# Rescheduling the HGRN head pipeline in mixer_ab: deeper stagger, a fourth state tile, paired spatial-mix banks, re-homed staging tiles and a later value projection

A Trainium2 kernel in Tile, reviewed for correctness before it was run.

## The reference

~~~python
import jax, jax.numpy as jnp
from jax import lax
import numpy as np
D_MODEL = 2048
BATCH = 1
SEQ = 256
DEPTH = 2
A_WIDTH = D_MODEL // 2
A_HEADS = 8
A_HEAD_DIM = A_WIDTH // A_HEADS
GMLP_CHUNK = 128
B_WIDTH = D_MODEL // 2
B_HEAD_DIM = 128
B_HEADS = B_WIDTH // B_HEAD_DIM
HGRN_CHUNK = 64
C_HEAD_DIM = 128
C_HEADS = D_MODEL // C_HEAD_DIM
ATTN_BLOCK = 128
FFN_HIDDEN = ((8 * D_MODEL // 3 + 255) // 256) * 256
CONV_WIDTH = 3
RMS_EPS = 1e-6
N_AB = (DEPTH + 1) // 2
N_C = DEPTH // 2
AB_IN = 2 * A_WIDTH + 4 * B_WIDTH
C_IN = 4 * D_MODEL + C_HEADS
kernel_name = "hybrid_gmlp_hgrn2_fox_convffn"
def rms_norm(x, gain):
    xf = x.astype(jnp.float32)
    y = xf * lax.rsqrt(jnp.mean(xf * xf, axis=-1, keepdims=True) + RMS_EPS)
    return (y * gain.astype(jnp.float32)).astype(x.dtype)
def hgrn2(q, f_logit, i, g, lower_bound, o_gain):
    bsz, seq, _ = q.shape
    dt = q.dtype
    f32 = jnp.float32
    shp = (bsz, seq, B_HEADS, B_HEAD_DIM)
    fl = f_logit.astype(f32).reshape(shp)
    lb = lower_bound.astype(f32).reshape(B_HEADS, B_HEAD_DIM)
    log_f = jnp.logaddexp(jnp.log(lb), jnp.log1p(-lb) + jax.nn.log_sigmoid(fl))
    k = (1.0 - lb) * jax.nn.sigmoid(-fl)
    nc = seq // HGRN_CHUNK
    def chunks(t):
        return t.reshape(bsz, nc, HGRN_CHUNK, B_HEADS, -1).transpose(1, 0, 3, 2, 4)
    qc = chunks(q.astype(f32).reshape(shp))
    kc = chunks(k)
    vc = chunks(i.astype(f32).reshape(shp))
    lfc = chunks(log_f)
    mask = jnp.tril(jnp.ones((HGRN_CHUNK, HGRN_CHUNK), dtype=bool))
    def step(state, xs):
        q_c, k_c, v_c, lf_c = xs
        G = jnp.cumsum(lf_c, axis=2)
        o_inter = jnp.einsum('bhtk,bhkv->bhtv', q_c * jnp.exp(G), state)
        diff = G[:, :, :, None, :] - G[:, :, None, :, :]
        decay = jnp.exp(jnp.where(mask[:, :, None], diff, -jnp.inf))
        scores = jnp.einsum('bhtk,bhtsk,bhsk->bhts', q_c, decay, k_c)
        o_intra = jnp.einsum('bhts,bhsv->bhtv', scores, v_c)
        G_end = G[:, :, -1:, :]
        new_state = (jnp.exp(G_end[:, :, 0, :])[..., None] * state
                     + jnp.einsum('bhsk,bhsv->bhkv', k_c * jnp.exp(G_end - G), v_c))
        return new_state, o_inter + o_intra
    s0 = jnp.zeros((bsz, B_HEADS, B_HEAD_DIM, B_HEAD_DIM), f32)
    _, o = lax.scan(step, s0, (qc, kc, vc, lfc))
    o = o.transpose(1, 0, 3, 2, 4).reshape(shp)
    o = rms_norm(o, o_gain) * jax.nn.silu(g.astype(f32).reshape(shp))
    return o.reshape(bsz, seq, B_WIDTH).astype(dt)
def mixer_ab(h, w_in, sp_w, sp_b, v_gain, lower_bound, o_gain, w_out):
    bsz, seq, _ = h.shape
    cuts = [A_WIDTH, 2 * A_WIDTH, 2 * A_WIDTH + B_WIDTH,
            2 * A_WIDTH + 2 * B_WIDTH, 2 * A_WIDTH + 3 * B_WIDTH]
    u, v, q, f, i, g = jnp.split(h @ w_in, cuts, axis=-1)
    u = jax.nn.gelu(u, approximate=False)
    v = jax.nn.gelu(v, approximate=False)
    v = rms_norm(v.reshape(bsz, seq, A_HEADS, A_HEAD_DIM), v_gain.reshape(A_HEADS, A_HEAD_DIM))
    v = v.reshape(bsz, seq // GMLP_CHUNK, GMLP_CHUNK, A_HEADS, A_HEAD_DIM)
    w_causal = sp_w * jnp.tril(jnp.ones((GMLP_CHUNK, GMLP_CHUNK), sp_w.dtype))
    mixed = jnp.einsum('hts,bcshd->bcthd', w_causal, v) + sp_b.T[:, :, None]
    y_a = u * mixed.reshape(bsz, seq, A_WIDTH)
    y_b = hgrn2(q, f, i, g, lower_bound, o_gain)
    return jnp.concatenate([y_a, y_b], axis=-1) @ w_out
def mixer_c(h, w_in, b_f, q_gain, k_gain, w_out):
    bsz, seq, _ = h.shape
    shp = (bsz, seq, C_HEADS, C_HEAD_DIM)
    q, k, v, g, f = jnp.split(h @ w_in, [D_MODEL, 2 * D_MODEL, 3 * D_MODEL, 4 * D_MODEL], axis=-1)
    q = rms_norm(q.reshape(shp), q_gain)
    k = rms_norm(k.reshape(shp), k_gain)
    v = v.reshape(shp)
    log_f = jax.nn.log_sigmoid(f.astype(jnp.float32) + b_f.astype(jnp.float32))
    c = jnp.cumsum(log_f, axis=1).transpose(0, 2, 1)
    scale = C_HEAD_DIM ** -0.5
    outs = []
    for blk in range(seq // ATTN_BLOCK):
        lo, hi = blk * ATTN_BLOCK, (blk + 1) * ATTN_BLOCK
        s = jnp.einsum('bthd,bshd->bhts', q[:, lo:hi], k[:, :hi]).astype(jnp.float32) * scale
        s = s + c[:, :, lo:hi, None] - c[:, :, None, :hi]
        causal = (lo + jnp.arange(ATTN_BLOCK))[:, None] >= jnp.arange(hi)[None, :]
        p = jax.nn.softmax(jnp.where(causal, s, -jnp.inf), axis=-1).astype(v.dtype)
        outs.append(jnp.einsum('bhts,bshd->bthd', p, v[:, :hi]))
    o = jnp.concatenate(outs, axis=1).reshape(bsz, seq, D_MODEL) * jax.nn.sigmoid(g)
    return o @ w_out
def conv_ffn(h, w_up, conv_w, conv_b, w_down):
    seq = h.shape[1]
    z = h @ w_up
    zp = jnp.pad(z, ((0, 0), (CONV_WIDTH - 1, 0), (0, 0)))
    z = sum(conv_w[j] * zp[:, j:j + seq] for j in range(CONV_WIDTH)) + conv_b
    a, b = jnp.split(z, 2, axis=-1)
    return (jax.nn.silu(a) * b) @ w_down
def setup_inputs(seed: int = 0) -> dict:
    key = jax.random.key(seed)
    ks = jax.random.split(key, 20)
    f32 = jnp.float32
    def dense(k, shape, fan_in):
        return jax.random.normal(k, shape, f32) * (fan_in ** -0.5)
    def gain(k, shape):
        return 1.0 + 0.02 * jax.random.normal(k, shape, f32)
    def small(k, shape, s=0.02):
        return s * jax.random.normal(k, shape, f32)
    return {
        "x": jax.random.normal(ks[0], (BATCH, SEQ, D_MODEL), f32),
        "mix_norm": gain(ks[1], (DEPTH, D_MODEL)),
        "ab_w_in": dense(ks[2], (N_AB, D_MODEL, AB_IN), D_MODEL),
        "ab_sp_w": dense(ks[3], (N_AB, A_HEADS, GMLP_CHUNK, GMLP_CHUNK), GMLP_CHUNK),
        "ab_sp_b": small(ks[4], (N_AB, A_HEADS, GMLP_CHUNK)),
        "ab_v_norm": gain(ks[5], (N_AB, A_WIDTH)),
        "hgrn_gamma": small(ks[6], (DEPTH + 1, B_WIDTH)),
        "hgrn_o_norm": gain(ks[7], (N_AB, B_HEAD_DIM)),
        "ab_w_out": dense(ks[8], (N_AB, A_WIDTH + B_WIDTH, D_MODEL), A_WIDTH + B_WIDTH),
        "c_w_in": dense(ks[9], (N_C, D_MODEL, C_IN), D_MODEL),
        "c_b_f": small(ks[10], (N_C, C_HEADS), 0.1),
        "c_q_norm": gain(ks[11], (N_C, C_HEAD_DIM)),
        "c_k_norm": gain(ks[12], (N_C, C_HEAD_DIM)),
        "c_w_out": dense(ks[13], (N_C, D_MODEL, D_MODEL), D_MODEL),
        "ffn_norm": gain(ks[14], (DEPTH, D_MODEL)),
        "ffn_w_up": dense(ks[15], (DEPTH, D_MODEL, 2 * FFN_HIDDEN), D_MODEL),
        "ffn_conv_w": dense(ks[16], (DEPTH, CONV_WIDTH, 2 * FFN_HIDDEN), CONV_WIDTH),
        "ffn_conv_b": small(ks[17], (DEPTH, 2 * FFN_HIDDEN)),
        "ffn_w_down": dense(ks[18], (DEPTH, FFN_HIDDEN, D_MODEL), FFN_HIDDEN),
    }
def reference(x, mix_norm, ab_w_in, ab_sp_w, ab_sp_b, ab_v_norm, hgrn_gamma, hgrn_o_norm,
              ab_w_out, c_w_in, c_b_f, c_q_norm, c_k_norm, c_w_out, ffn_norm, ffn_w_up,
              ffn_conv_w, ffn_conv_b, ffn_w_down):
    lb_table = jnp.cumsum(jax.nn.softmax(hgrn_gamma.astype(jnp.float32), axis=0), axis=0)
    for l in range(DEPTH):
        j = l // 2
        h = rms_norm(x, mix_norm[l])
        if l % 2 == 0:
            h = mixer_ab(h, ab_w_in[j], ab_sp_w[j], ab_sp_b[j], ab_v_norm[j],
                         lb_table[l], hgrn_o_norm[j], ab_w_out[j])
        else:
            h = mixer_c(h, c_w_in[j], c_b_f[j], c_q_norm[j], c_k_norm[j], c_w_out[j])
        x = x + h
        h = rms_norm(x, ffn_norm[l])
        x = x + conv_ffn(h, ffn_w_up[l], ffn_conv_w[l], ffn_conv_b[l], ffn_w_down[l])
    return x
_drawn_inputs = setup_inputs
def setup_inputs(seed=0):
    import zlib
    import numpy as np
    out = dict(_drawn_inputs(seed))
    spreads = {}
    factors = {'ab_sp_b': 5.729,
     'ab_v_norm': 7.688,
     'hgrn_gamma': 8.0,
     'hgrn_o_norm': 5.718,
     'c_b_f': 5.06,
     'c_q_norm': 8.0,
     'c_k_norm': 8.0,
     'ffn_norm': 2.862,
     'ffn_conv_b': 3.042}
    for name, (base, spread) in spreads.items():
        noise = np.random.default_rng([zlib.crc32(name.encode()), seed]).standard_normal(out[name].shape)
        drawn = base * np.exp(spread * noise) if base else spread * noise
        out[name] = __import__('jax').numpy.asarray(drawn.astype(out[name].dtype))
    for name, factor in factors.items():
        out[name] = (out[name] * factor).astype(out[name].dtype)
    return out
~~~

## The kernel before

This version passed the check below.

Parts that the change does not touch are left out, as marked.

~~~python
import math
from contextlib import ExitStack
import concourse.bass as bass
import concourse.tile as tile
from concourse import mybir
from concourse._compat import with_exitstack
F32 = mybir.dt.float32
F32R = mybir.dt.float32r
U16 = mybir.dt.uint16
AF = mybir.ActivationFunctionType
ALU = mybir.AluOpType
AX = mybir.AxisListType
P = 128
S = 256
D = 2048
KT = D // P
NH = 8
CH = 16
HID = 5632
HT = HID // P
STEPS = ((3, 1), (3, 1), (3, 2), (2, 0))
BLK = 32
LAG = 6
LOW = 64
WAIT = 4
PACE = 4
EPS = 1e-6
WARM = 8
FETCH = {0: (0, 1), 1: (1, 1), 2: (2, 2), 4: (4, 2), 6: (6, 2), 8: (8, 2), 10: (10, 2), 12: (12, 2), 14: (14, 2)}
LANE = 64
SMALL = 4
LEVELS = (64, 32, 16, 8, 4, 2, 1)
NL = len(LEVELS)
MCOLS = 2 * (NL + 1) * P
C_MIX, C_FFN, C_GAM = 0, 32, 64
C_ON, C_VN, C_QN, C_KN, C_BF = 88, 89, 97, 98, 99
C_CW = 100
C_CB = C_CW + 2 * 3 * 2 * HT
NPP = C_CB + 2 * 2 * HT
K_ID, K_TRI, K_CM, K_REV = 0, 128, 256, 384
NK = K_REV + P
LNEXP = "natural_log_exp_and_others"
TABLE = {AF.Ln: LNEXP, AF.Exp: LNEXP, AF.Sigmoid: "sigmoid_and_others",
         AF.Gelu: "gelu_and_others", AF.Silu: "silu_and_others"}
@with_exitstack
def tile_trunk(ctx: ExitStack, tc: tile.TileContext, x, pp_d, cst_d, mlev_d, msk_d,
               w_v, w_f, w_g, w_i, w_q, w_u, w_abo, w_cf, w_cqkv, w_cg, w_co, w_up, w_dn, spw_d, spb_d, out):
    nc = tc.nc
    V, SC, PE = nc.vector, nc.scalar, nc.tensor
    cp = ctx.enter_context(tc.tile_pool(name="cp", bufs=1))
    wp = ctx.enter_context(tc.tile_pool(name="wp", bufs=4))
    apool = ctx.enter_context(tc.tile_pool(name="ap", bufs=KT))
    tp = ctx.enter_context(tc.tile_pool(name="tp", bufs=2))
    pm = ctx.enter_context(tc.tile_pool(name="pm", bufs=4, space=bass.MemoryType.PSUM))
# ... lines 55 to 60 left out
    for c0, n in ((0, 1), (1, 1), (2, 2), (4, 2), (6, 2), (8, 4), (12, 4)):
        t = cp.tile([P, n, S], F32, tag=f"x{c0}", name=f"x{c0}")
# ... lines 63 to 65 left out
    pp = cp.tile([P, -(-NPP // LANE) * LANE], F32, tag="pp", name="pp")
    cst = cp.tile([P, NK], F32, tag="cst", name="cst")
    ones = cp.tile([P, P], F32, tag="ones", name="ones")
    one1 = cp.tile([P, LANE], F32, tag="one1", name="one1")[:, 0:1]
# ... lines 70 to 75 left out
    def act(out_, in_, func, **kw):
        name = TABLE.get(func)
        if name is not None and name != epoch["set"]:
            ld = SC.preload_act_table_set(name)
            for o in epoch["ops"]:
                tc.add_manual_dep(ld.ins, o.ins.name, order, reason="table order")
            epoch.update(set=name, load=ld, ops=[ld])
        r = SC.activation(out_, in_, func, **kw)
        if name is not None:
            tc.add_manual_dep(r.ins, epoch["load"].ins.name, order, reason="table order")
# ... lines 86 to 93 left out
    def bank():
        return psum["pool"].tile([P, 512], F32, tag="px", name=nm("px"), bufs=psum["banks"])
    def banks(stack, n):
        psum.update(pool=stack.enter_context(tc.tile_pool(name=nm("px"), bufs=1, space=bass.MemoryType.PSUM)), banks=n)
# ... lines 98 to 101 left out
    def tick():
        steps[0] += 1
        while queue and len(flight) < depth[0]:
            flight.append(queue.pop(0))
        for g in list(flight):
            if next(g, flight) is flight:
                flight.remove(g)
    depth = [2]
    def start(g):
        if next(g, g) is not g:
            flight.append(g)
    warm = pm.tile([P, 512], F32, tag="pm", name="warm")
    for i in range(WARM):
        PE.matmul(warm[:, 0:P], ones, ones, start=True, stop=True)
    def drain():
        while flight or queue:
            tick()
    deep = {"pool": None, "turn": 0, "dma": None}
    def in_turn(r):
        if deep["dma"] is not None:
            tc.add_manual_dep(r.ins, deep["dma"].ins.name, order, reason="queue order")
        deep["dma"] = r
    def fetch_x(k):
        if k in FETCH:
# ... lines 126 to 128 left out
    def three(n):
        deep["turn"] += 1
        if deep["pool"] is not None and deep["turn"] > 12 and deep["turn"] % 2:
            pool, nw, ns = deep["pool"], 2, 2
        else:
            pool, nw, ns = wp, 4, 3
        w = pool.tile([P, n], F32, tag="w", name=nm("w"), bufs=nw)
        wh = pool.tile([P, n], F32R, tag="wh", name=nm("wh"), bufs=ns)
        wl = pool.tile([P, n], F32R, tag="wl", name=nm("wl"), bufs=ns)
        return w, wh, wl
    def halves(w, wh, wl):
        r = deep["wh"] = SC.activation(wh, w, AF.Copy)
        deep["wl"] = V.tensor_tensor(wl, w, wh.bitcast(F32), ALU.subtract)
        return r
    def weights(src, n, rows=None):
# ... lines 144 to 147 left out
    def project_first(wsrc, norm, then):
        ps = [[pm.tile([P, 512], F32, tag="pm", name=nm("pm")) for _ in range(2)] for _ in range(2)]
# ... lines 150 to 188 left out
        for g in range(2):
            for k in range(KT // 2, KT, 2):
                if g == 0:
                    fetch_x(k)
                    for i in range(2):
                        norm.feed_split(k + i)
                if "hold" in deep:
                    tick()
                w, wh, wl = three(1024)
                in_turn(nc.sync.dma_start(w, wsrc[g][:, k * 512:(k + 2) * 512]))
                r = halves(w, wh, wl)
                if "hold" not in deep:
                    deep["hold"] = r
                    then()
                for T in range(2):
                    piece(k, 2, g, wh, wl, range(2), T)
            yield ps[g]
        deep["dma"] = None
    def project(wsrc, acts, chunks=(8, 8), k0=0, run=2, narrow=False):
        ps = pm.tile([P, 512], F32, tag="pm", name=nm("pm"))
        nk = sum(chunks)
        done = 0
        for c in chunks:
# ... lines 212 to 214 left out
            for k1 in range(0, c, run):
# ... lines 216 to 223 left out
                for k in ks:
                    PE.matmul(ps, wh[:, k * P:(k + 1) * P], acts[done + k],
                              start=done + k == 0, stop=False, skip_group_check=True)
                for k in ks:
                    deep["last"] = PE.matmul(ps[:, S:2 * S], wl[:, k * P:(k + 1) * P], acts[done + k][:, 0:S],
                                             start=False, stop=done + k == nk - 1, skip_group_check=True)
            done += c
        return ps
    def project_tok(wsrc, norm, room=None):
        ps = [pm.tile([P, 512], F32, tag="pm", name=nm("pm")) for _ in range(2)]
        for k in range(0, KT, 2):
# ... lines 235 to 241 left out
            for T in range(2):
                for i in range(2):
# ... lines 244 to 249 left out
                    PE.matmul(ps[T], ah, l, start=False, stop=False)
                    deep["last"] = PE.matmul(ps[T], al, h, start=False, stop=k + i == KT - 1)
        return ps
    def project_four(w4, acts, n, k0=0, ks=None, ps=None, more=False):
        begun = ps is not None
        ps = ps or [pm.tile([P, 512], F32, tag="pm", name=nm("pm")) for _ in range(2)]
        ks = ks or range(0, n, 2)
        for k in ks:
# ... lines 258 to 260 left out
            for T in range(2):
                for i in range(2):
# ... lines 263 to 266 left out
                    PE.matmul(ps[T], ah, l, start=False, stop=False)
                    deep["mm"] = deep["last"] = PE.matmul(ps[T], al, h, start=False,
                                                          stop=not more and k + i == ks[-1] + 1)
        return ps
# ... lines 271 to 280 left out
    def fold(ps):
        t = tp.tile([P, S], F32, tag="ev", name=nm("ev"), bufs=3)
# ... lines 283 to 310 left out
    def held(r, last="wh"):
        tc.add_manual_dep(r.ins, deep[last].ins.name, order, reason="not before")
# ... lines 313 to 322 left out
    def rsq(dst, src, n):
        tag = "sq" if dst.shape[-1] == S else "rm"
        cols = dst.shape[-1] if dst.shape[-1] == S else LANE // math.prod(dst.shape[1:-1])
        m, t = (tp.tile(list(dst.shape[:-1]) + [max(cols, dst.shape[-1])], F32, tag=tag, name=nm(n_))
# ... lines 327 to 336 left out
    class Norm:
        def __init__(self, col, turn=False):
# ... lines 339 to 342 left out
            self.acc = cp.tile([P, S], F32, tag="acc", name=nm("acc"), bufs=2)
            self.n = 0
        def feed_split(self, k, eng=SC):
            a = apool.tile([P, 512], F32R, tag="a", name=nm("a"), bufs=KT)
            split(a, xT[k], pp[:, self.col + k:self.col + k + 1], eng, self.turn)
            self.a[k] = a
        def feed_square(self, k, eng=None):
            if self.n == 0:
                r = SC.activation(self.acc, xT[k], AF.Square)
            else:
                sq = tp.tile([P, S], F32, tag="sq", name=nm("sq"))
                r = SC.activation(sq, xT[k], AF.Square)
            if "mm" not in deep:
                tc.add_manual_dep(r.ins, deep["hold"].ins.name, order, reason="not before")
# ... lines 357 to 362 left out
        def finish_tok(self):
            p2 = bank()
            for T in range(2):
                lhs = self.acc[:, T * P:(T + 1) * P] if not self.turn else view(self.acc, T, (2, P))
                r = PE.matmul(p2[:, 2 * T:2 * T + 2], lhs, ones[:, 0:2], start=True, stop=True)
                if "mm" in deep:
                    tc.add_manual_dep(r.ins, deep["mm"].ins.name, order, reason="not before")
            Rt = cp.tile([P, LANE], F32, tag="Rt", name=nm("Rt"), bufs=2)[:, 0:2]
# ... lines 371 to 374 left out
        def finish(self, tok=False):
            ps = bank()
            PE.matmul(ps[:, 0:S], ones, self.acc, start=True, stop=True)
            R = cp.tile([P, S], F32, tag="R", name=nm("R"), bufs=2)
            rsq(R, ps[:, 0:S], D)
# ... lines 380 to 384 left out
    def add_x(m, ps):
        t = tp.tile([P, S], F32, tag="ev", name=nm("ev"), bufs=3)
# ... lines 387 to 407 left out
    def mixer_ab(norm):
        es = ExitStack()
        hp = es.enter_context(tc.tile_pool(name="hp", bufs=1))
        px = banks(es, 2)
        def quad(n):
            return hp.tile([P, 512], F32R, tag="two", name=nm(n), bufs=2 * NH)
        def keep(n):
            return hp.tile([P, S], F32, tag="mg" if n == "mg" else "lf", name=nm(n), bufs=NH)
        gv, late = [], []
        def finish():
            for k in range(KT):
                norm.feed_square(k)
                if k % 2:
                    yield
            late.extend(norm.finish(tok=True))
        for g, ps in enumerate(project_first(w_v, norm, lambda: queue.append(finish()))):
            v = hp.tile([P, 2, 512], F32, tag="tok", name=nm("gv"), bufs=2)
            gv.append(v)
            if g == 0:
                SC.activation(v[:, 0], ps[0], AF.Copy)
                SC.activation(v[:, 1], ps[1], AF.Copy)
            else:
                drain()
                R, Rt = late
                last = ps
        A = norm.a
        def fetch_late(*args):
            r = SC.dma_start(*args)
            tc.add_manual_dep(r.ins, deep["hold"].ins.name, order, reason="queue order")
        fetch_late(cst, cst_d)
        fetch_late(pp[:, C_FFN:C_CW], pp_d[:, C_FFN:C_CW])
        def wide(n):
            return hp.tile([P, 1024], F32, tag="QK", name=nm(n), bufs=2)
        wt = [wide("wt").rearrange("p (h c) -> p h c", h=NH) for _ in range(2)]
        fetch_late(wt[0], spw_d)
        fetch_late(wt[1], spb_d.partition_broadcast(P))
        fetch_late(pp[:, C_CW:NPP], pp_d[:, C_CW:NPP])
        msk = hp.tile([P, NL * P], U16, tag="msk", name="msk")
        kst = hp.tile([P, NL * P], F32, tag="smk", name="kst", bufs=1)
        fetch_late(kst, msk_d)
        V.tensor_copy(msk, kst)
        V.tensor_tensor(wt[0], wt[0], cst[:, K_TRI:K_TRI + P].unsqueeze(1)
                        .to_broadcast([P, NH, P]), ALU.mult)
        mg = [keep("mg") for _ in range(NH)]
        def mix(h):
            ps = bank()
            for c in range(2):
                d0 = (h % 4) * P
                PE.matmul(ps[:, c * P:(c + 1) * P], gv[h // 4][:, c, d0:d0 + P], wt[0][:, h],
                          start=True, stop=True)
            V.scalar_tensor_tensor(mg[h].rearrange("p (c t) -> p c t", c=2),
                                   ps[:, 0:S].rearrange("p (c t) -> p c t", c=2),
                                   pp[:, C_VN + h:C_VN + h + 1],
                                   wt[1][:, h].unsqueeze(1).to_broadcast([P, 2, P]),
                                   ALU.mult, ALU.add)
        ss = hp.tile([P, LANE], F32, tag="ss", name="ss")
        def mixes():
            for g in (1, 0):
                yield
                for T in range(2):
                    held(act(gv[g][:, T], last[T] if g else gv[0][:, T], AF.Gelu, scale=Rt[:, T:T + 1]))
            for g in (1, 0):
                for T in range(2):
                    i = (2 * g + T) * 4
                    j = hp.tile([P, 512], F32, tag="smk", name=nm("junk"), bufs=1)
                    held(V.tensor_tensor(j, gv[g][:, T], gv[g][:, T], ALU.mult), "wl")
                    V.tensor_reduce(ss[:, i:i + 4], j.rearrange("p (h d) -> p h d", d=P), AX.X, ALU.add)
                    yield
            yield
            rsq(ss[:, 0:2 * NH], ss[:, 0:2 * NH], P)
            bound()
            for g in range(2):
                yield
                for T in range(2):
                    i = (2 * g + T) * 4
                    v4 = gv[g][:, T].rearrange("p (h d) -> p h d", d=P)
                    held(V.tensor_tensor(v4, v4, ss[:, i:i + 4].unsqueeze(2).to_broadcast([P, 4, P]),
                                         ALU.mult), "wl")
            yield
            yield
            for h in range(NH):
                mix(h)
                yield
        ps = bank()
        PE.matmul(ps[:, 0:2], cst[:, K_REV:K_REV + P], Rt, start=True, stop=True)
        Rr = hp.tile([P, LANE], F32, tag="Rr", name="Rr")[:, 0:2]
        V.tensor_copy(Rr[:, 0:1], Rt[:, 0:1])
        V.tensor_copy(Rr[:, 1:2], ps[:, 1:2])
        gam = pp[:, C_GAM:C_GAM + 3 * NH]
        gm = hp.tile([P, LANE], F32, tag="gm", name="gm")
        mx, sm_, lb, omlb = (gm[:, i * NH:(i + 1) * NH] for i in range(4))
        ge = gm[:, 4 * NH:7 * NH]
        g3 = [gam[:, i * NH:(i + 1) * NH] for i in range(3)]
        e3 = [ge[:, i * NH:(i + 1) * NH] for i in range(3)]
        def bound():
            V.tensor_tensor(mx, g3[0], g3[1], ALU.max)
            V.tensor_tensor(mx, mx, g3[2], ALU.max)
            for i in range(3):
                V.tensor_tensor(e3[i], g3[i], mx, ALU.subtract)
            act(ge, ge, AF.Exp)
            V.tensor_tensor(omlb, e3[1], e3[2], ALU.add)
            V.tensor_tensor(sm_, omlb, e3[0], ALU.add)
            V.reciprocal(sm_, sm_)
            V.tensor_tensor(omlb, omlb, sm_, ALU.mult)
            V.tensor_tensor(lb, e3[0], sm_, ALU.mult)
            V.tensor_scalar(lb, lb, 2.0 ** -63, None, ALU.max)
        queue.append(mixes())
        lf, kq = [], []
        def gates(j, z):
            for _ in range(LAG):
                yield
            for i in range(4):
                l = keep("lf")
                t = hp.tile([P, 4, P], F32, tag="two", name=nm("kq"), bufs=2 * NH)
                first, second = view(z, i * S, (2, P)), view(z, (i + 1) * S - 1, (-2, P))
                held(act(l[:, 0:P], first, AF.Sigmoid))
                act(l[:, P:S], second, AF.Sigmoid)
                act(t[:, 0], first, AF.Sigmoid, scale=-1.0)
                act(t[:, 3], second, AF.Sigmoid, scale=-1.0)
                h = len(kq)
                ks = view(t, 0, (3 * P, 2), (1, P))
                V.tensor_scalar(ks, ks, omlb[:, h:h + 1], None, ALU.mult)
                lf.append(l)
                kq.append(t)
                yield
        for j in range(2):
            ps = project_four(w_f[4 * j:4 * j + 4], A, KT)
            z, tmp = (hp.tile([P, 1024], F32, tag="E", name=nm(n), bufs=2) for n in ("zf", "tmp"))
            for T in range(2):
                SC.activation(z[:, T * 512:(T + 1) * 512], ps[T], AF.Copy, scale=Rt[:, T:T + 1])
            t = hp.tile([P, 1024], F32, tag="o", name=nm("turn"), bufs=2)
            transposed(lambda T: z[:, T * 512:(T + 1) * 512], tmp, t.rearrange("p (m t) -> p m t", m=4))
            queue.append(gates(j, t))
        yB = [None] * KT
        depth[0] = 4
        itoks, left, os_ = [], [NH], []
        def tied(r):
            tc.add_manual_dep(r.ins, deep["last"].ins.name, order, reason="not before")
        H = P // 2
        sts = [hp.tile([P, 2, P], F32, tag=f"st{i}", name=f"st{i}") for i in range(3)]
        for st in sts:
            V.memset(st[H:P, 0, 0:H], 0.0)
            V.memset(st[0:H, 1, H:P], 0.0)
        within = [px.tile([P, 512], F32, tag=f"lv{i}", name=f"lv{i}") for i in range(2)]
        for w in within:
            V.memset(w, 0.0)
        first = [0]
        def hgrn(h):
            l, t = lf[h], kq[h]
            d0 = (h % 4) * P
            while steps[0] < first[0]:
                yield
            first[0] = steps[0] + PACE
            yield
            yield
            SC.activation(l, l, AF.Identity, bias=lb[:, h:h + 1], scale=omlb[:, h:h + 1])
            st = sts[h % 3]
            dg = bank()
            for T in range(2):
                for r in (0, H):
                    PE.matmul(dg[r:r + H, T * H:(T + 1) * H], t[:, 3 * T, r:r + H], t[:, 2 - T, r:r + H],
                              start=True, stop=True)
            for r in (0, H):
                V.tensor_tensor(st[r:r + H, :, r:r + H], dg[r:r + H, 0:P].rearrange("p (a b) -> p a b", a=2),
                                ident[r:r + H, r:r + H].unsqueeze(1).to_broadcast([H, 2, H]), ALU.mult)
            yield
            V.tensor_tensor(t[:, 1:3], t[:, 1:3], view(l, P, (-P, 2), (1, P)), ALU.mult)
            E = hp.tile([P, NL, 2, P], F32, tag="E", name=nm("E"), bufs=2)
            tot = l
            tots = hp.tile([P, S], F32, tag="tot", name=nm("tot"), bufs=1)
            for li in reversed(range(NL)):
                n = LEVELS[li]
                m = P // n
                for sl in range(2):
                    two = P + n if sl else 3 * P + n
                    SC.activation(E[:, li, sl].rearrange("p (b two n) -> p b two n", two=2, n=n),
                                  view(t, P * sl, (2 * n, 64 // n), (two, 2), (1, n)), AF.Copy)
                if li:
                    both = view(t, 0, (2 * P + n, 2), (2 * n, P // n), (1, n))
                    V.tensor_tensor(both, both, view(tot, 1, (-1, 2), (2, m), (0, n)), ALU.mult)
                    nt = tots[:, S - 2 * m:S - m]
                    V.tensor_tensor(nt, view(tot, 0, (2, m)), view(tot, 1, (2, m)), ALU.mult)
                    tot = nt
                else:
                    even = view(t, 0, (P, 2), (1, n))
                    V.tensor_tensor(even, even, view(tot, 1, (m, 2), (0, n)), ALU.mult)
                if n in (4, 16):
                    yield
            for _ in range(4):
                yield
            for li in reversed(range(1, NL)):
                d = within[(li - 1) // 4]
                for r in (0, H):
                    c = (li - 1) % 4 * P + r
                    tied(PE.matmul(d[r:r + H, c:c + H], E[:, li, 0, r:r + H], E[:, li, 1, r:r + H],
                                   start=True, stop=True))
            xps = bank()
            for r in (0, H):
                tied(PE.matmul(xps[r:r + H, P:P + H], E[:, 0, 0, r:r + H], E[:, 0, 1, H - r:P - r],
                               start=True, stop=True))
            tied(PE.matmul(xps[:, 0:P], t[:, 0], t[:, 1], start=True, stop=True))
            s128 = hp.tile([P, P], F32, tag="s128", name=nm("s128"), bufs=3)
            SC.activation(back(s128), xps[:, 0:P], AF.Copy)
            for r in (0, H):
                SC.activation(st[r:r + H, r // H, H - r:P - r], xps[r:r + H, P:P + H], AF.Copy)
            for li in reversed(range(1, NL)):
                n = LEVELS[li]
                c = (li - 1) % 4 * P
                sv = view(st[:, 1], 0, (2 * n, 64 // n), (n - P, 2), (1, n))
                V.copy_predicated(sv, *(t_.rearrange("p (b two n) -> p b two n", two=2, n=n)
                                        for t_ in (msk[:, li * P:(li + 1) * P], within[(li - 1) // 4][:, c:c + P])))
            s1 = hp.tile([P, P], F32, tag="s1", name=nm("s1"), bufs=2)
            SC.activation(back(s1), st[:, 1], AF.Copy)
            yield
            yield
            yield
            while len(itoks) <= h // 4 or steps[0] < itoks[h // 4][1] + 2:
                yield
            itok = itoks[h // 4][0]
            op = bank()
            i0, i1 = (itok[:, T, d0:d0 + P] for T in range(2))
            tied(PE.matmul(op[:, 0:P], st[:, 0], i0, start=True, stop=True))
            tied(PE.matmul(op[:, P:S], s128, i0, start=True, stop=False))
            tied(PE.matmul(op[:, P:S], s1, i1, start=False, stop=True))
            so = hp.tile([P, LANE], F32, tag="so", name=nm("so"), bufs=2)[:, 0:2]
            ot = hp.tile([P, P], F32, tag="ot", name=nm("ot"), bufs=1)
            for T in range(2):
                SC.activation(ot, op[:, T * P:(T + 1) * P], AF.Square,
                              accum_out=so[:, T:T + 1])
            rsq(so, so, P)
            for T in range(2):
                SC.activation(os_[h // 4][:, T, d0:d0 + P], op[:, T * P:(T + 1) * P], AF.Copy,
                              scale=so[:, T:T + 1])
            left[0] -= 1
        gz = []
        def values(j):
            ps = project_tok(w_i[j], norm, lambda: hp.tile([P, 512], F32R, tag="ar", name=nm("ar"), bufs=2))
            itok = hp.tile([P, 2, 512], F32, tag="tok", name=nm("itok"), bufs=2)
            for T in range(2):
                SC.activation(itok[:, T], ps[T], AF.Copy, scale=Rr[:, T:T + 1])
            itoks.append((itok, steps[0]))
        silu = []
        def gated(j):
            while left[0] > NH - 4 * (j + 1):
                yield
            z, t = gz[j], os_[j].rearrange("p t c -> p (t c)")
            while len(silu) < j:
                yield
            yield
            for T in range(2):
                yield
                held(act(z[:, T], z[:, T], AF.Silu))
                V.tensor_tensor(z[:, T], z[:, T], os_[j][:, T], ALU.mult)
            yield
            transposed(lambda T: z[:, T], hp.tile([P, 1024], F32, tag="tok", name=nm("tmp"), bufs=2),
                       t.rearrange("p (m t) -> p m t", m=4))
            yield
            silu.append(j)
            for _ in range(LAG - 1):
                yield
            for i in range(4):
                y = yB[8 + 4 * j + i] = quad("yb")
                held(split_pairs(y, t[:, i * S:(i + 1) * S], pp[:, C_ON:C_ON + 1]))
                yield
        for h in range(NH):
            if h in (3, 6):
                values(h // 4)
            while len(kq) <= h:
                tick()
            if h % 4 == 0:
                os_.append(hp.tile([P, 2, 512], F32, tag="o", name=nm("o"), bufs=2))
            z = fold(project(w_q[h], A))
            V.tensor_tensor(kq[h][:, 2], z[:, 0:P], R[:, 0:P], ALU.mult)
            V.tensor_tensor(back(kq[h][:, 1]), z[:, P:S], R[:, P:S], ALU.mult)
            queue.append(hgrn(h))
        for j in range(2):
            ps = project_four(w_g[4 * j:4 * j + 4], A, KT)
            gz.append(wide("gz").rearrange("p (t c) -> p t c", t=2))
            for T in range(2):
                SC.activation(gz[j][:, T], ps[T], AF.Copy, scale=Rt[:, T:T + 1])
            queue.append(gated(j))
        def spatial(j, z):
            for _ in range(LAG):
                yield
            for i in range(4):
                b = 4 * j + i
                u = keep("zu")
                held(act(u.rearrange("p (t n) -> p t n", t=2), view(z, i * S, (1, 2), (2, P)), AF.Gelu))
                V.tensor_tensor(u, u, mg[b], ALU.mult)
                yB[b] = quad("ya")
                split(yB[b], u, turn=True)
                yield
        for j in range(2):
            ps = project_four(w_u[4 * j:4 * j + 4], A, KT)
            z, tmp = (hp.tile([P, 1024], F32, tag="E", name=nm(n), bufs=2) for n in ("zu", "tmp"))
            for T in range(2):
                SC.activation(z[:, T * 512:(T + 1) * 512], ps[T], AF.Copy, scale=Rt[:, T:T + 1])
            t = hp.tile([P, 1024], F32, tag="tok", name=nm("turn"), bufs=2)
            transposed(lambda T: z[:, T * 512:(T + 1) * 512], tmp, t.rearrange("p (m t) -> p m t", m=4))
            depth[0] = 4
            queue.append(spatial(j, t))
        nxt = Norm(C_FFN, turn=True)
        def product(k):
            n = (k + 8) % KT
# ... lines 712 to 717 left out
        for q in range(4):
            if q == 0:
                ps = stretch(0, (0, 2, 4, 6, 8, 10), more=True)
                ahead = stretch(1, (0, 2, 4, 6), more=True)
                stretch(0, (12, 14), ps=ps)
            elif q == 1:
# ... lines 724 to 726 left out
            z = hp.tile([P, 2, 512], F32, tag="tok", name=nm("zo"), bufs=2)
            tmp = hp.tile([P, 1024], F32, tag="E", name=nm("tmp"), bufs=2)
            dst = wide("dst").rearrange("p (m t) -> p m t", m=4)
            if q == 0:
                depth[0] = 2
            add_four(q, ps, z, tmp, dst, nxt)
        es.close()
        banks(ctx, 4)
        return nxt
    def mixer_c(norm):
        es = ExitStack()
        hp = es.enter_context(tc.tile_pool(name="cpool", bufs=1))
        dp = es.enter_context(tc.tile_pool(name="dp", bufs=1, space=bass.MemoryType.DRAM))
        A = norm.a
        early = project_tok(w_cqkv[0], norm), project_tok(w_cqkv[CH // 4], norm)
        drain()
        depth[0] = 2
        R, Rt = norm.finish(), norm.Rt
        yB = []
        gq = hp.tile([P, LANE], F32, tag="gq", name="gq")[:, 0:1]
        V.tensor_scalar(gq, pp[:, C_QN:C_QN + 1], float(P) ** -0.5, None, ALU.mult)
        ct = hp.tile([P, 2, 2 * CH], F32, tag="ct", name="ct")[..., 0:CH]
        cb = hp.tile([P, CH * S], F32, tag="big", name="cb").rearrange("p (h s) -> p h s", s=S)
        def forget():
            w2 = hp.tile([P, KT, LOW + CH], F32R, tag="w2", name="w2")
            V.memset(w2.bitcast(F32), 0.0)
            ps = pm.tile([P, 512], F32, tag="pm", name=nm("pm"))
            for k0 in range(0, KT, 8):
                tick()
                w = wp.tile([P, 1024], F32, tag="w", name=nm("w"), bufs=4)
# ... lines 757 to 763 left out
            t = hp.tile([CH, 512], F32, tag="f2", name="f2")
            SC.activation(t, ps[LOW:LOW + CH], AF.Copy)
            V.tensor_tensor(t, ps[0:CH], t, ALU.add)
            f, fa, on = (hp.tile([CH, S], F32, tag=n, name=n) for n in ("f", "fa", "on"))
            fc = hp.tile([P, S], F32, tag="fc", name="fc")
# ... lines 769 to 778 left out
            cd = dp.tile([CH, S], F32, tag="cd", name="cd")
# ... lines 780 to 784 left out
        def columns(fc):
            ps = bank()
            for T in range(2):
                PE.transpose(ps[:, T * P:(T + 1) * P], fc[:, T * P:(T + 1) * P], ident)
# ... lines 789 to 791 left out
        def attend(h, q, k, v, o):
            d0 = (h % 4) * P
            qk = hp.tile([P, 2, S], F32, tag="qk", name=nm("qk"), bufs=2)
# ... lines 795 to 798 left out
            yield
            sp = bank()
            PE.matmul(sp[:, 0:P], qk[:, 0, 0:P], qk[:, 1, 0:P], start=True, stop=True)
            PE.matmul(sp[:, P:3 * P], qk[:, 0, P:S], qk[:, 1], start=True, stop=True)
            sc = hp.tile([P, 3, P], F32, tag="sc", name=nm("sc"), bufs=3)
            scf = sc.rearrange("p a b -> p (a b)")
# ... lines 805 to 810 left out
            mxs = hp.tile([P, LANE], F32, tag="mxs", name=nm("mxs"), bufs=2)[:, 0:2]
            sms = hp.tile([P, LANE], F32, tag="sms", name=nm("sms"), bufs=4)[:, 0:2]
            parts = ((0, P), (P, 3 * P))
            for T, (a, b) in enumerate(parts):
                V.tensor_reduce(mxs[:, T:T + 1], scf[:, a:b], AX.X, ALU.max, negate=True)
            for T, (a, b) in enumerate(parts):
                last = act(scf[:, a:b], scf[:, a:b], AF.Exp, bias=mxs[:, T:T + 1],
                           accum_out=sms[:, T:T + 1])
            V.reciprocal(sms, sms)
            yield
            yield
            pps = bank()
            for b in range(3):
                r = PE.transpose(pps[:, b * P:(b + 1) * P], sc[:, b], ident)
                tc.add_manual_dep(r.ins, last.ins.name, order, reason="in a row")
            pt = hp.tile([P, 3 * P], F32, tag="pt", name=nm("pt"), bufs=2)
            SC.activation(pt, pps[:, 0:3 * P], AF.Copy)
            yield
            op = bank()
            v0, v1 = (v[:, T, d0:d0 + P] for T in range(2))
            PE.matmul(op[:, 0:P], pt[:, 0:P], v0, start=True, stop=True)
            PE.matmul(op[:, P:S], pt[:, P:S], v0, start=True, stop=False)
            PE.matmul(op[:, P:S], pt[:, S:3 * P], v1, start=False, stop=True)
            for T in range(2):
                SC.activation(o[:, T, d0:d0 + P], op[:, T * P:(T + 1) * P], AF.Copy, scale=sms[:, T:T + 1])
            left[0] -= 1
        def piece(tag, bufs):
            return hp.tile([P, 1024], F32, tag=tag, name=nm(tag), bufs=bufs).rearrange("p (t c) -> p t c", t=2)
# ... lines 839 to 842 left out
        for g in range(CH // 4):
            qkv = []
            ss = hp.tile([P, 2, 2, LANE // 4], F32, tag="ss", name=nm("ss"), bufs=2)[..., 0:4]
            for j in range(3):
# ... lines 847 to 852 left out
                for T in range(2):
                    SC.activation(z[:, T], ps[T], AF.Copy, scale=Rt[:, T:T + 1])
                    if j < 2:
                        s = hp.tile([P, 512], F32, tag="junk", name=nm("junk"), bufs=1)
# ... lines 857 to 872 left out
        def gate(q, z):
# ... lines 874 to 882 left out
            for i in range(4):
                if not room:
                    tag, n = ("big", 8) if not yB else ("o", 2)
                    w = hp.tile([P, n * 512], F32R, tag=tag, name=nm("yc"), bufs=1 if n > 2 else CH // 4)
# ... lines 887 to 891 left out
        for q in range(CH // 4):
# ... lines 893 to 896 left out
            queue.append(gate(q, z))
        nxt = Norm(C_FFN + KT, turn=True)
        for q in range(4):
            ps = project_four(w_co[4 * q:4 * q + 4], yB, KT)
# ... lines 901 to 903 left out
    def ffn(l, norm, last):
        es = ExitStack()
        hp = es.enter_context(tc.tile_pool(name="fp", bufs=1))
        deep.update(pool=es.enter_context(tc.tile_pool(name="fw", bufs=1)), turn=0)
        A = norm.a
        depth[0] = 4
        nxt = None if last else Norm(C_MIX + KT)
        def room():
            return (hp.tile([P, 1024], F32, tag="tmp", name=nm("tmp"), bufs=1),
                    hp.tile([P, 4, S], F32, tag="zt", name=nm("zt"), bufs=2))
        def four(j0):
            ps = project_four(w_up[l, j0:j0 + 4], A, KT)
            tmp, zt = room()
            def empty():
                while norm.Rt is None:
                    yield
                z = [hp.tile([P, 512], F32, tag="z", name=nm("z"), bufs=2) for _ in range(2)]
# ... lines 921 to 926 left out
        def conv(z, j, half):
# ... lines 928 to 931 left out
            c = hp.tile([P, S], F32, tag="conv", name=nm("conv"), bufs=6)
# ... lines 933 to 936 left out
        def up(j0):
# ... lines 938 to 948 left out
            def fill():
                yield from eb
                for i in range(4):
                    b = conv(zb[:, i], HT + j0 + i, 1)
                    V.tensor_tensor(b, b, ca[i], ALU.mult)
                    t = hp.tile([P, 512], F32R, tag="hid", name=nm("hid"), bufs=20)
                    split(t, b, turn=True)
                    hid.append(t)
                    yield
            start(fill())
        y = hp.tile([P, 2, D], F32, tag="y", name=nm("y"))
        def add_y(q, finish):
            tmp, zt = room()
            near = last and q == 2
            transposed(lambda T: y[:, T, q * 512:(q + 1) * 512], tmp, zt,
                       (nc.sync, nc.gpsimd, SC) if near else (nc.sync, nc.gpsimd))
            def rest():
                for _ in range(3 if near else LAG - 2 * (q == 3)):
                    yield
                for i in range(4):
# ... lines 969 to 972 left out
                    if not near and (q < 3 or i % 2):
                        yield
                if q == 3 and not last:
                    for _ in range(WAIT):
                        yield
                    yield from nxt.finish_tok()
            queue.append(rest())
        def finish_x(m):
            if last:
                t, i, end = part[m]
                if m >= KT - 4:
# ... lines 984 to 988 left out
        def down(k0, hid, first, final):
            n = len(hid)
            for q in range(4):
                if last and final and q == 3:
                    for m in range(4 * q, KT):
# ... lines 994 to 996 left out
                        if not end:
                            t = tp.tile([P, S], F32, tag="ev", name=nm("ev"), bufs=3)
# ... lines 999 to 1011 left out
                if final:
                    add_y(q, True)
        j0, k0, hid = 0, 0, []
        for g, (now, ahead) in enumerate(STEPS):
# ... lines 1016 to 1018 left out
            n, final = 4 * now, g == len(STEPS) - 1
            if last and final:
                add_y(3, False)
            while len(hid) < k0 + n:
                tick()
            down(k0, hid[k0:k0 + n], g == 0, final)
            k0 += n
        if last:
            drain()
        deep["pool"] = None
        es.close()
        return nxt
    norm = mixer_ab(Norm(C_MIX))
    norm = ffn(0, norm, False)
    norm = mixer_c(norm)
    ffn(1, norm, True)
def _constants(np):
    r = np.arange(P)
# ... lines 1037 to 1040 left out
    cst[:, K_REV:K_REV + P] = np.eye(P)[::-1]
    mlev = np.zeros((P, 2, NL + 1, P), np.float32)
    mlev[:, 0, 0] = r[:, None] > r[None, :]
    mlev[:, 1, 0] = (r[:, None] <= r[None, :])[::-1, ::-1]
    msk = np.zeros((P, NL, P), np.float32)
    for i, n in enumerate(LEVELS):
        mid = (r // (2 * n)) * 2 * n + n - 1
# ... lines 1048 to 1052 left out
        msk[:, i] = (block[:, None] == block[None, :]) & (half[:, None] != half[None, :])
    return cst, mlev.reshape(P, MCOLS), msk.reshape(P, NL * P)
def kernel(**inputs):
    import numpy as np
# ... lines 1057 to 1095 left out
    for name, v in arrays.items():
        v = np.ascontiguousarray(v)
        feed[f"in_{name}"] = v
        args.append(nc.dram_tensor(f"in_{name}", v.shape, F32, kind="ExternalInput").ap())
    args.append(nc.dram_tensor("out", (P, KT, S), F32, kind="ExternalOutput").ap())
# ... lines 1101 to 1105 left out
~~~

## The change

The change gives each `hgrn` generator more slack between its vector work and its matmuls, so the tensor engine does not stall on it. The waits grow from four to five steps and from three to five, up to five generators may be in flight, and a fourth `st` tile covers the longer lifetime. The value projections move later in the head loop to match. Level matmuls are chained through `deep["last"]`, two spatial mixes share one PSUM bank, and the mask staging tile borrows an `E` slot so that SBUF use does not grow.

~~~diff
--- before.py
+++ after.py
@@ -442,16 +442,15 @@
         fetch_late(wt[0], spw_d)
         fetch_late(wt[1], spb_d.partition_broadcast(P))
         fetch_late(pp[:, C_CW:NPP], pp_d[:, C_CW:NPP])
         msk = hp.tile([P, NL * P], U16, tag="msk", name="msk")
-        kst = hp.tile([P, NL * P], F32, tag="smk", name="kst", bufs=1)
+        kst = hp.tile([P, NL, 2, P], F32, tag="E", name="kst", bufs=2).rearrange("p a b c -> p (a b c)")[:, 0:NL * P]
         fetch_late(kst, msk_d)
         V.tensor_copy(msk, kst)
         V.tensor_tensor(wt[0], wt[0], cst[:, K_TRI:K_TRI + P].unsqueeze(1)
                         .to_broadcast([P, NH, P]), ALU.mult)
         mg = [keep("mg") for _ in range(NH)]
-        def mix(h):
-            ps = bank()
+        def mix(h, ps):
             for c in range(2):
                 d0 = (h % 4) * P
                 PE.matmul(ps[:, c * P:(c + 1) * P], gv[h // 4][:, c, d0:d0 + P], wt[0][:, h],
                           start=True, stop=True)
@@ -468,9 +467,9 @@
                     held(act(gv[g][:, T], last[T] if g else gv[0][:, T], AF.Gelu, scale=Rt[:, T:T + 1]))
             for g in (1, 0):
                 for T in range(2):
                     i = (2 * g + T) * 4
-                    j = hp.tile([P, 512], F32, tag="smk", name=nm("junk"), bufs=1)
+                    j = hp.tile([P, 512], F32, tag="junk", name=nm("junk"), bufs=1)
                     held(V.tensor_tensor(j, gv[g][:, T], gv[g][:, T], ALU.mult), "wl")
                     V.tensor_reduce(ss[:, i:i + 4], j.rearrange("p (h d) -> p h d", d=P), AX.X, ALU.add)
                     yield
             yield
@@ -484,10 +483,12 @@
                     held(V.tensor_tensor(v4, v4, ss[:, i:i + 4].unsqueeze(2).to_broadcast([P, 4, P]),
                                          ALU.mult), "wl")
             yield
             yield
-            for h in range(NH):
-                mix(h)
+            for h in range(0, NH, 2):
+                ps = bank()
+                mix(h, ps[:, 0:S])
+                mix(h + 1, ps[:, S:2 * S])
                 yield
         ps = bank()
         PE.matmul(ps[:, 0:2], cst[:, K_REV:K_REV + P], Rt, start=True, stop=True)
         Rr = hp.tile([P, LANE], F32, tag="Rr", name="Rr")[:, 0:2]
@@ -538,14 +539,15 @@
             t = hp.tile([P, 1024], F32, tag="o", name=nm("turn"), bufs=2)
             transposed(lambda T: z[:, T * 512:(T + 1) * 512], tmp, t.rearrange("p (m t) -> p m t", m=4))
             queue.append(gates(j, t))
         yB = [None] * KT
-        depth[0] = 4
+        depth[0] = 5
         itoks, left, os_ = [], [NH], []
         def tied(r):
             tc.add_manual_dep(r.ins, deep["last"].ins.name, order, reason="not before")
+            return r
         H = P // 2
-        sts = [hp.tile([P, 2, P], F32, tag=f"st{i}", name=f"st{i}") for i in range(3)]
+        sts = [hp.tile([P, 2, P], F32, tag=f"st{i}", name=f"st{i}") for i in range(4)]
         for st in sts:
             V.memset(st[H:P, 0, 0:H], 0.0)
             V.memset(st[0:H, 1, H:P], 0.0)
         within = [px.tile([P, 512], F32, tag=f"lv{i}", name=f"lv{i}") for i in range(2)]
@@ -560,14 +562,14 @@
             first[0] = steps[0] + PACE
             yield
             yield
             SC.activation(l, l, AF.Identity, bias=lb[:, h:h + 1], scale=omlb[:, h:h + 1])
-            st = sts[h % 3]
+            st = sts[h % 4]
             dg = bank()
             for T in range(2):
                 for r in (0, H):
-                    PE.matmul(dg[r:r + H, T * H:(T + 1) * H], t[:, 3 * T, r:r + H], t[:, 2 - T, r:r + H],
-                              start=True, stop=True)
+                    tied(PE.matmul(dg[r:r + H, T * H:(T + 1) * H], t[:, 3 * T, r:r + H], t[:, 2 - T, r:r + H],
+                                   start=True, stop=True))
             for r in (0, H):
                 V.tensor_tensor(st[r:r + H, :, r:r + H], dg[r:r + H, 0:P].rearrange("p (a b) -> p a b", a=2),
                                 ident[r:r + H, r:r + H].unsqueeze(1).to_broadcast([H, 2, H]), ALU.mult)
             yield
@@ -592,21 +594,19 @@
                     even = view(t, 0, (P, 2), (1, n))
                     V.tensor_tensor(even, even, view(tot, 1, (m, 2), (0, n)), ALU.mult)
                 if n in (4, 16):
                     yield
-            for _ in range(4):
-                yield
-            for li in reversed(range(1, NL)):
-                d = within[(li - 1) // 4]
+            for _ in range(5):
+                yield
+            xps = bank()
+            tied(PE.matmul(xps[:, 0:P], t[:, 0], t[:, 1], start=True, stop=True))
+            for li in reversed(range(NL)):
+                d = within[(li - 1) // 4] if li else xps
                 for r in (0, H):
-                    c = (li - 1) % 4 * P + r
-                    tied(PE.matmul(d[r:r + H, c:c + H], E[:, li, 0, r:r + H], E[:, li, 1, r:r + H],
-                                   start=True, stop=True))
-            xps = bank()
-            for r in (0, H):
-                tied(PE.matmul(xps[r:r + H, P:P + H], E[:, 0, 0, r:r + H], E[:, 0, 1, H - r:P - r],
-                               start=True, stop=True))
-            tied(PE.matmul(xps[:, 0:P], t[:, 0], t[:, 1], start=True, stop=True))
+                    o = r if li else H - r
+                    c = (li - 1) % 4 * P + r if li else P
+                    deep["last"] = tied(PE.matmul(d[r:r + H, c:c + H], E[:, li, 0, r:r + H], E[:, li, 1, o:o + H],
+                                                  start=True, stop=True))
             s128 = hp.tile([P, P], F32, tag="s128", name=nm("s128"), bufs=3)
             SC.activation(back(s128), xps[:, 0:P], AF.Copy)
             for r in (0, H):
                 SC.activation(st[r:r + H, r // H, H - r:P - r], xps[r:r + H, P:P + H], AF.Copy)
@@ -617,11 +617,10 @@
                 V.copy_predicated(sv, *(t_.rearrange("p (b two n) -> p b two n", two=2, n=n)
                                         for t_ in (msk[:, li * P:(li + 1) * P], within[(li - 1) // 4][:, c:c + P])))
             s1 = hp.tile([P, P], F32, tag="s1", name=nm("s1"), bufs=2)
             SC.activation(back(s1), st[:, 1], AF.Copy)
-            yield
-            yield
-            yield
+            for _ in range(5):
+                yield
             while len(itoks) <= h // 4 or steps[0] < itoks[h // 4][1] + 2:
                 yield
             itok = itoks[h // 4][0]
             op = bank()
@@ -669,9 +668,9 @@
                 y = yB[8 + 4 * j + i] = quad("yb")
                 held(split_pairs(y, t[:, i * S:(i + 1) * S], pp[:, C_ON:C_ON + 1]))
                 yield
         for h in range(NH):
-            if h in (3, 6):
+            if h in (4, 7):
                 values(h // 4)
             while len(kq) <= h:
                 tick()
             if h % 4 == 0:
~~~

## The check

The check is the build for the chip, then a run in the instruction-level simulator with its race detector on. The run must end, and the outputs must be finite and agree with the reference within bounds. The ways it can end:

A. it passes
B. a data race: two accesses to the same memory (SBUF, PSUM or DRAM) that nothing orders, a PSUM bank conflict among them
C. a semaphore race: a wait that different increments can meet, or an increment or clear that is not ordered with a wait and can change what the wait sees
D. deadlock or hang: instructions wait on each other for ever, whether the build finds the cycle, the simulator stops, or the run times out
E. NaN or inf turns up in an output or on the way
F. wrong values: finite, but they differ from the reference by more than the check allows
G. a read of memory that was never written or still holds another tile's data, or an access out of bounds
H. the build refuses the kernel: no space, an operand or instruction that the hardware rules do not allow, or a check of the builder such as low-precision accumulation
I. the chip stops the program with an error

## The review, before the run

**Head loop and value projections (least trust).** The trigger was `if h in (3, 6): values(h // 4)`. It called `values(0)` at h=3 and `values(1)` at h=6. The new line is `if h in (4, 7):` with the same argument. 4 // 4 is 1 and 7 // 4 is 1, so `values(1)` runs twice and `values(0)` never runs.

Inside `values(j)`, j selects only the weights: `project_tok(w_i[j], ...)`. The result is appended to `itoks` without an index. After the h=4 call, `itoks[0]` holds the projection by `w_i[1]`, which is the `i` of heads 4–7. After h=7, `itoks[1]` holds the same values again.

The consumer is `itok = itoks[h // 4][0]`, sliced by `d0 = (h % 4) * P`. Heads 4–7 are therefore right, while heads 0–3 multiply their scores by the values of heads 4–7.

Nothing stalls, because the wait looks only at the list's length, which reaches 1 and then 2, and at `steps[0]`, which every tick raises. All data is written and finite.

The error is not small. Four of eight heads, 512 of the 2048 columns entering `w_out`, carry unrelated values. The later RMS norm fixes only their scale, and the `hgrn_o_norm` gain is about 5.7. The resulting error is of the order of the residual stream itself.

**State tiles.** A head starting at step s writes `st` at s+2, runs its levels at s+10 and runs `op` at s+15. With `PACE` 4, head h+4 starts no earlier than s+16 and writes `sts[h % 4]` at s+18. Four tiles suffice.

The hidden `project` body probably ticks twice and `project_tok` eight times, which fits 32 steps for eight heads. On that count `itoks[0]` arrives 13 steps after head 0 starts. Its wait of two more ends exactly at s+15, so the pipeline is not delayed.

**Rotating slots.**
- `E` (2 bufs): live s+3 to s+10, and head h+2 first writes at s+11. Safe.
- `s128` (3) and `s1` (2): live s+10 to s+15, and head h+2 comes at s+18. Safe.
- `kst` now takes an `E` slot. It has 896 columns inside a 1792-column tile. Its only reader, `V.tensor_copy(msk, kst)`, is emitted before `zf` and `tmp`, so the slot frees.
- SBUF: `smk` (3584 B) goes; `junk` (2048 B) and a fourth `st` (1024 B) come. Net saving is 512 B per partition.

**In-flight limit.** `gates(1)` plus four heads is five, which matches `depth[0] = 5`. Later it is two heads plus `gated(0)`. No generator waits for one that cannot be admitted.

**PSUM.** There are 4 `pm`, 2 `px` and 2 `lv` banks, eight in all as before. The paired `mix` writes columns 0–255 and 256–511, each by complete start/stop matmuls. The Trainium skill's PSUM page says a starting matmul clears the written bits of its zone but leaves the data, so the first half survives the second half's start. Tile orders the vector read against the later writes in the same bank.

Moving the `xps[:, 0:P]` matmul ahead of the levels is safe for the same reason.

**Level loop indices.** For li = 0, `o = H - r` and `c = P` give the old `H - r:P - r` and `P:P + H`. For li > 0, `o = r` and the column are unchanged.

**Manual dependencies.** `tied` now returns its instruction. `deep["last"]` always names an earlier PE matmul, so edges point backwards and cannot form a cycle on their own. `within` is written and consumed without a yield between, so heads do not interleave on it in program order.

**Numerics.** No dtype, table or scale changes. No new read of unwritten memory was found.

Chances: A 2%, B 1%, C 1%, D 3%, E 1%, F 89%, G 1%, H 1%, I 1%.

Forecast: F.

## The result

The version gave wrong values.

~~~text
output 0 (1, 256, 2048): relative error 9.400e-01 (under 2e-2 is asked for); farthest at (0, 10, 543): -28.723127365112305 for 17.351268768310547
~~~

## The repair

A later version passed the same check. Against the failing version:

~~~diff
--- before.py
+++ after.py
@@ -664,19 +664,19 @@
             silu.append(j)
             for _ in range(LAG - 1):
                 yield
             for i in range(4):
                 y = yB[8 + 4 * j + i] = quad("yb")
                 held(split_pairs(y, t[:, i * S:(i + 1) * S], pp[:, C_ON:C_ON + 1]))
                 yield
         for h in range(NH):
             if h in (4, 7):
-                values(h // 4)
+                values(len(itoks))
             while len(kq) <= h:
                 tick()
             if h % 4 == 0:
                 os_.append(hp.tile([P, 2, 512], F32, tag="o", name=nm("o"), bufs=2))
             z = fold(project(w_q[h], A))
             V.tensor_tensor(kq[h][:, 2], z[:, 0:P], R[:, 0:P], ALU.mult)
             V.tensor_tensor(back(kq[h][:, 1]), z[:, P:S], R[:, P:S], ALU.mult)
             queue.append(hgrn(h))
         for j in range(2):
~~~

## Why

The fault is one trigger line in the head loop, in a change that otherwise reschedules the pipeline:

```
if h in (4, 7):
    values(h // 4)
```

The loop index served two purposes. It said when to project the values, and `h // 4` turned the same number into the half of the heads to project. With the old triggers this gave 3 // 4 = 0 and 6 // 4 = 1. With the new ones it gives 4 // 4 = 1 and 7 // 4 = 1. So `values(1)` runs twice and `values(0)` never runs.

Inside `values(j)` the argument selects only the weights, in `project_tok(w_i[j], ...)`. The result goes into `itoks` by `itoks.append((itok, steps[0]))`, so its place is set by call order and not by j. After the trip h=4, `itoks[0]` holds the projection by `w_i[1]`. After the trip h=7, `itoks[1]` holds the same projection again.

The consumer is `itok = itoks[h // 4][0]`, sliced at `d0 = (h % 4) * P`. Heads 4 to 7 read slot 1 and get the right values. Heads 0 to 3 read slot 0 and get columns 0 to 511 of the second half: head 0 uses the values of head 4, head 1 those of head 5, and so on. Their scores are right and are multiplied by the wrong matrix.

Nothing else could object. The wait tests only the length, which reaches 1 and then 2, and the step count, which every tick raises. Every tile is written before it is read, the shapes match, and all numbers are finite. The run therefore ends and only the comparison fails.

Four heads of 128 are 512 of the 2048 columns that enter `w_out`. That product and the layers after it mix all columns, so the error is not confined to the columns of those heads. The tool reports a relative error of 9.400e-01 against 2e-2, which fits unrelated data in a quarter of the columns that enter `w_out`. A rounding error would not normally look like this.

The repair changes one line to `values(len(itoks))`. The argument is evaluated before the call appends, so it is 0 on the first call and 1 on the second. Selection and storage now follow the same counter, so slot j holds the projection by `w_i[j]`, whichever two trips are chosen as triggers. This cures the fault; it does not hide it from the check.

The repaired version keeps every other line of the change and passes the same check. That clears the rest as causes:
- the `E` slot for `kst`;
- the paired `mix` bank;
- `depth[0] = 5`;
- the fourth `st` tile;
- the longer waits;
- the reordered level matmuls and `deep["last"]`.

The evidence does not derive the figure 0.94, nor does it explain why the farthest element is at (0, 10, 543). A version with the old triggers (3, 6) and the other lines of the change was not run. Whether the new timing is faster is not shown either.

## On a chip

The fault would do the same harm on a chip: the program itself multiplies the scores of heads 0 to 3 by the values of heads 4 to 7, with no race and no status to reveal it. This rests on the kernel's code; no run on a chip is shown.

## The review in hindsight

The review named the cause and the letter. The deciding step was evaluating `h // 4` at both new triggers, "4 // 4 is 1 and 7 // 4 is 1", and then asking where the result is stored. Seeing that `itoks` is filled by append and read by `h // 4` showed which heads go wrong. Seeing that the wait tests only the length and the step count, not which values are stored, ruled out a hang at that wait and pointed to finite wrong values.

The size estimate was a judgement, not a calculation, but it was enough to exclude an error below the bound.

The count of steps for the arrival of `itoks[0]` rests on a guess about lines left out, marked with "probably". The forecast does not depend on it. The places called safe, among them the `E` slots, the paired bank and the in-flight limit of five, agree with the repaired version, which keeps them and passes.

## What to carry to other kernels

When a change moves the trips on which something is triggered, evaluate at each new trip every expression that uses the loop index, because the index may also select data. Where results are appended and later read by position, check that the selector and the position run through the same sequence. A wait on a list's length shows that enough items exist, not that they are the right ones.
